# A change to a kernel

A Trainium2 kernel in raw Bass. Each change is traced through the code before it is run; then its result is given, and at the end why.

## The inputs

From the reference program:

~~~python
D_MODEL = 1024
BATCH = 1
SEQ = 1024
DEPTH = 1
GRID_W = 64
CTX_LEN = 256
MIX_DIM = D_MODEL
ATT_DIM = MIX_DIM // 2
CONV_DIM = MIX_DIM - ATT_DIM
HEAD_DIM = 64
N_HEADS = ATT_DIM // HEAD_DIM
NA_ROWS = 8
NA_COLS = 16
CONV_WIDTH = 31
D_FF = 4 * D_MODEL
IN_PROJ_DIM = 3 * ATT_DIM + 2 * CONV_DIM
N_MOD = 6
ROPE_BASE = 10000.0
EPS = 1e-6
MEM_LEN = 256
N_HEADS_MLA = 8
QK_NOPE_DIM = 64
QK_ROPE_DIM = 32
QK_HEAD_DIM = QK_NOPE_DIM + QK_ROPE_DIM
V_HEAD_DIM = 64
Q_LORA_RANK = 3 * D_MODEL // 8
KV_LORA_RANK = D_MODEL // 4
MLA_WIDTH = N_HEADS_MLA * V_HEAD_DIM
CONV_WIDTH_2 = D_MODEL // 2
CONV_K = 3
N_HEADS_MEM = 4
MEM_HEAD_DIM = 128
MEM_WIDTH = N_HEADS_MEM * MEM_HEAD_DIM
N_BRANCH = 3
Q_BLOCK = 128
IN_SIZES = (Q_LORA_RANK, KV_LORA_RANK, QK_ROPE_DIM,
            CONV_WIDTH_2, CONV_WIDTH_2, CONV_WIDTH_2,
            MEM_WIDTH,
            MLA_WIDTH, CONV_WIDTH_2, MEM_WIDTH,
            N_BRANCH * D_MODEL)
IN_WIDTH = sum(IN_SIZES)
def setup_inputs(seed=0):
    out = dict(first_inputs(seed))
    for name, value in second_inputs(seed + 1).items():
        if name != "x":
            out[name + "_2"] = value
    return out
def setup_inputs(seed=0):
    import zlib
    import numpy as np
    out = dict(_drawn_inputs(seed))
    spreads = {}
    factors = {'ctx': 2.682,
     'norm1_g': 8.0,
     'norm2_g': 5.147,
     'dw_bias': 8.0,
     'conv_ln_g': 8.0,
     'conv_ln_b': 8.0,
     'rpb': 6.693,
     'b_gate_2': 4.6,
     'q_norm_g_2': 8.0,
     'kv_norm_g_2': 7.921,
     'q_head_g_2': 8.0,
     'k_head_g_2': 8.0,
     'mem_norm_g_2': 8.0,
     'mem_q_g_2': 8.0,
     'mem_k_g_2': 8.0,
     'conv_b_2': 6.959}
    for name, (base, spread) in spreads.items():
        noise = np.random.default_rng([zlib.crc32(name.encode()), seed]).standard_normal(out[name].shape)
        drawn = base * np.exp(spread * noise) if base else spread * noise
        out[name] = __import__('jax').numpy.asarray(drawn.astype(out[name].dtype))
    for name, factor in factors.items():
        out[name] = (out[name] * factor).astype(out[name].dtype)
    return out
~~~

## The kernel

This version passes the check below. Parts that the changes do not touch are left out, as marked.

~~~python
from contextlib import ExitStack
import numpy as np
import concourse.bass as bass
from concourse import mybir
F32 = mybir.dt.float32
F32R = mybir.dt.float32r
I32 = mybir.dt.int32
ALU = mybir.AluOpType
ACT = mybir.ActivationFunctionType
AX = mybir.AxisListType.X
P = 128
T = 1024
TT = T // P
HALF = 512
D = 1024
KD = D // P
CTX = 256
EPS = 1e-6
W_GRID = 64
ROWS = T // W_GRID
HEADS = 8
HD = 64
NA_R, NA_C = 8, 16
TAPS = 31
# ... lines 25 to 30 left out
QK = 96
NOPE = 64
ROPE = 32
NQL, NKVL = 3, 2
MH = 4
EARLY_TAPS = 15
TABLE = 2 * W_GRID - 1
# ... lines 38 to 40 left out
for _name, _n in [("c", 16), ("b_ada", 48), ("norm1", 8), ("norm2", 8), ("final", 8), ("norm_2", 8),
                  ("memn", 8), ("ln_g", 4), ("ln_b", 4), ("dwb", 4), ("dww", 4 * TAPS), ("b_gate", 24),
                  ("qn", 3), ("kvn", 2), ("qh", 1), ("kh", 1), ("cw", 12), ("cb", 4), ("mq", 1), ("mk", 1),
                  ("invf", 1), ("sign", 1), ("khr", 1)]:
# ... lines 45 to 50 stand in the diff
N_UNITS = sum(n for _, n in STAGE_UNITS)
UNIT0 = {}
_at = 0
for _name, _n in STAGE_UNITS:
    UNIT0[_name] = _at
    _at += _n
ATTN_SPLIT = UNIT0["out1"] + 2
# ... lines 58 to 71 stand in the diff
        at = (nc.sbuf_base + 63) // 64 * 64
        return at, at + 43 * 1024 + 512
    base, arena = sbuf_map()
    def fixed(name, shape, offset, dt=F32):
        return nc.alloc_sbuf_tensor_at(name, [P, *shape], dt, offset=base + offset)
    def place(name, shape, kib, dt=F32):
        return nc.alloc_sbuf_tensor_at(name, [P, *shape], dt, offset=arena + int(kib * 1024))
    KIB = 1024
    w_raw = fixed("w_raw", [2, 1024], 0)
    w_hi = fixed("w_hi", [2, 1024], 8 * KIB, F32R)
    w_lo = fixed("w_lo", [2, 1024], 16 * KIB, F32R)
    tmp = fixed("tmp", [4, T], 24 * KIB)
# ... lines 84 to 91 stand in the diff
    a1, a1c, a2 = der[:, 64:72], der[:, 72:80], der[:, 80:88]
    silu_c = der[:, 88:104]
    qh_s, mq_s = der[:, 104:105], der[:, 105:106]
    one_col = der[:, 106:107]
    eps_col = der[:, 107:108]
# ... lines 97 to 100 left out
    ctx_sb = place("ctx_sb", [KD, CTX], 36)
    hc_hi = place("hc_hi", [KD, CTX], 44, F32R)
    hc_lo = place("hc_lo", [KD, CTX], 52, F32R)
# ... lines 104 to 126 left out
    x1 = place("x1", [KD, T], 128)
    h2_hi = place("h2_hi", [KD, T], 96, F32R)
    h2_lo = place("h2_lo", [KD, T], 32, F32R)
    ff_hi = place("ff_hi", [KD, T], 0, F32R)
    ff_lo = place("ff_lo", [KD, T], 64, F32R)
    q_h = place("q_h", [HEADS, T], 0)
    k_h = place("k_h", [HEADS, T], 64)
# ... lines 134 to 140 stand in the diff
    kv_lat = place("kv_lat", [NKVL, T], 128)
    k_pe = place("k_pe", [T], 136)
    cos2 = place("cos2", [T], 140)
    kvl_hi = place("kvl_hi", [NKVL, T], 144, F32R)
    kvl_lo = place("kvl_lo", [NKVL, T], 152, F32R)
# ... lines 146 to 153 left out
    hm_hi = place("hm_hi", [KD, CTX], 141, F32R)
    hm_lo = place("hm_lo", [KD, CTX], 149, F32R)
    m_k = place("m_k", [MH, CTX], 157)
    m_v = place("m_v", [2, HALF], 133)
    q_mem = place("q_mem", [MH, T], 0)
# ... lines 159 to 162 left out
    rs1_again = place("rs1_again", [T], 160)
    prob = nc.alloc_sbuf_tensor_at("prob", [P, 2, T], F32, offset=base + 24 * KIB)
    prob_t = nc.alloc_sbuf_tensor_at("prob_t", [P, 2, TT, P], F32, offset=base + 32 * KIB)
# ... lines 166 to 171 stand in the diff
        if tag in SHARED:
            name = f"{SHARED[tag][0]}_{what}"
        if name not in sems:
            sems[name] = nc.alloc_semaphore(name)
        return sems[name]
    def reach(e, name, value):
        tag, _, what = name.partition("_")
        if tag in SHARED:
            kind, before = SHARED[tag]
            value = value + sum(COUNTS.get(f"{t}_{what}", n) for t, n in before)
        e.wait_ge(sem(name), value)
    raw_loaded = [sem("raw_loaded_0"), sem("raw_loaded_1")]
    free = [sem("region_free_0"), sem("region_free_1")]
    unit_split, unit_done = sem("unit_split"), sem("unit_done")
    class Pos:
        def __init__(self):
            self.use = 0
            self.count = {}
# ... lines 190 to 192 left out
        def add(self, name, n=1):
# ... lines 194 to 198 left out
    def copy(e, dst, src, **kw):
        return e.activation(dst, src, ACT.Copy, **kw)
    def mm3(pe, dst, wh, wl, xh, xl, first, last):
        pe.matmul(dst, wh, xh, start=first, stop=False)
        pe.matmul(dst, wh, xl, start=False, stop=False)
        return pe.matmul(dst, wl, xh, start=False, stop=last)
    def project(pe, use, unit, xh, xl, nk, width=T, m=P, off=0, step=P, wait_k=None):
        r, s = use % 2, unit % 2
        pe.wait_ge(unit_split, unit + 1)
        wait_region(pe, use)
        for lo in range(0, width, HALF):
            n = min(HALF, width - lo)
            for k in range(nk):
                if wait_k is not None and lo == 0:
                    wait_k(k)
                w = slice(off + k * step, off + k * step + m)
                last = mm3(pe, region[0:m, r, lo:lo + n], w_hi[:, s, w], w_lo[:, s, w],
                           xh[:, k, lo:lo + n], xl[:, k, lo:lo + n], k == 0, k == nk - 1)
        return last
# ... lines 218 to 240 left out
    def project_tokens(pe, use, units, xh, xl, nk, tiles, cols, rhs):
        r = use % 2
        wait_region(pe, use)
        for i, t in enumerate(tiles):
            for k in range(nk):
                xs = slice(t * P, t * P + P)
                dst = region[:, r, i * cols:(i + 1) * cols]
                pe.matmul(dst, xh[:, k, xs], rhs(w_hi, k), start=(k == 0), stop=False)
# ... lines 249 to 254 stand in the diff
            for lo in range(0, width, HALF):
                n = min(HALF, width - lo)
# ... lines 257 to 259 left out
    class Chain:
        def __init__(self, e, name):
            self.e, self.s, self.n = e, sem(name), 0
# ... lines 263 to 266 left out
    def meet(e, pos, engines=2, wait=True):
        n = pos.add(f"meet{engines}")
        e.drain().then_inc(sem(f"stage_end_{engines}"), 1)
        if wait:
            reach(e, f"stage_end_{engines}", engines * n)
    def rms_act(e, ch, tag, src, nk, width, n, scale_from_ready=None, tmp=tmp, rs=3):
        for k in range(nk):
# ... lines 274 to 277 left out
            e.activation(tmp[:, k % 2, 0:width], src(k), ACT.Square).then_inc(sem(f"{tag}_sq"), 1)
        reach(e, f"{tag}_sqmm", nk)
        root_act(e, tag, tmp[:, rs, 0:width], aux[:, 0:width], n, eps_col)
    def root_act(e, tag, dst, src, n, eps):
        e.activation(dst, src, ACT.Sqrt, scale=1.0 / n, bias=eps).then_inc(sem(f"{tag}_root"), 1)
    def inverse_dve(e, tag, k, root):
        reach(e, f"{tag}_root", k)
        e.reciprocal(root, root).then_inc(sem(f"{tag}_rs"), 1)
        reach(e, f"{tag}_rs", k)
    def rms_pe(e, tag, nk, width, tmp=tmp):
        column_sums(e, tag, lambda k: tmp[:, k % 2], nk, width)
    def rms_dve(e, ch, tag, width, tmp=tmp, rs=3):
        inverse_dve(e, tag, 1, tmp[:, rs, 0:width])
    def norm_act(e, ch, tag, nk, width, hi, scale, bias, func=ACT.Identity, tmp=tmp):
        for k in range(nk):
            t = tmp[:, k % 2, 0:width]
            reach(e, f"{tag}_nm", k + 1)
# ... lines 295 to 301 stand in the diff
                            ALU.subtract).then_inc(sem(f"{tag}_lo"), 1)
# ... lines 303 to 309 stand in the diff
        reach(e, f"{tag}_lo", nk)
    def split_act(e, tag, k, dst, src):
        copy(e, dst, src).then_inc(sem(f"{tag}_hi"), 1)
# ... lines 313 to 346 left out
        for _ in range(N_ADA):
            pos.next_use()
        reach(e, "ada_tr", N_ADA)
        both = pv[:, 0, 0:32].rearrange("p (m two) -> p m two", two=2)
        ch(e.tensor_tensor(mod_x[:, 0:16], both[:, :, 0], sp_("b_ada", 16), ALU.add))
        ch(e.tensor_tensor(mod_c, both[:, :, 1], sp_("b_ada", 16), ALU.add))
        ch(e.scalar_tensor_tensor(out=a1, in0=mod_x[:, 8:16], scalar=1.0, in1=sp_("norm1", 8), op0=ALU.add, op1=ALU.mult))
        ch(e.scalar_tensor_tensor(out=a1c, in0=mod_c[:, 8:16], scalar=1.0, in1=sp_("norm1", 8), op0=ALU.add, op1=ALU.mult))
# ... lines 355 to 388 left out
        ch(e.scalar_tensor_tensor(out=a2, in0=mod_x[:, 32:40], scalar=1.0, in1=sp_("norm2", 8), op0=ALU.add, op1=ALU.mult))
# ... lines 390 to 443 left out
        def rotate(dst, src, done=None):
# ... lines 445 to 464 left out
        for _ in range(6):
# ... lines 466 to 482 left out
        def __init__(self, tag, heads, nkeys, bufs, score, v_of, store, bias=None, extra=None, beside_pe=None, beside_dve=None):
            self.beside_pe, self.beside_dve = beside_pe, beside_dve
            self.tag, self.n, self.nkeys, self.nkt = tag, heads * TT, nkeys, nkeys // P
            self.score, self.v_of, self.store, self.bias, self.extra = score, v_of, store, bias, extra
            self.split = min(self.nkt, 4)
            self.prob, self.prob_t = bufs
        def s(self, what):
            return sem(f"{self.tag}_{what}")
        def pe(self, e, pos):
            uses = {}
            def scores(i):
                use = uses[i] = pos.next_use()
                wait_region(e, use)
                self.score(e, i, region[:, use % 2]).then_inc(self.s("scored"), 1)
            def turn(i):
                reach(e, self.tag + "_prob", i + 1)
                if i:
                    reach(e, self.tag + "_pt_a", i)
                    if self.nkt > self.split:
                        reach(e, self.tag + "_pt_b", i)
                for b in range(self.nkt):
                    last = e.transpose(aux[:, b * P:(b + 1) * P], self.prob[:, i % 2, b * P:(b + 1) * P], ident[:])
                last.then_inc(self.s("turned"), 1)
            def values(i):
                reach(e, self.tag + "_pt_a", i + 1)
                if self.nkt > self.split:
                    reach(e, self.tag + "_pt_b", i + 1)
                if i >= 2:
                    reach(e, self.tag + "_stored", i - 1)
                if self.beside_pe:
                    self.beside_pe(e, i)
                for b in range(self.nkt):
                    last = e.matmul(pv[:, i % 2, 0:P], self.prob_t[:, i % 2, b], self.v_of(i, b),
                                    start=(b == 0), stop=(b == self.nkt - 1))
                last.then_inc(self.s("summed"), 1)
            for i in range(self.n + 3):
                if i < self.n:
                    scores(i)
                if 2 <= i < self.n + 2:
                    turn(i - 2)
                if i >= 3:
                    values(i - 3)
        def act(self, e, pos, ch):
            def exps(i):
                use = pos.next_use()
                src = self.prob[:, i % 2, 0:self.nkeys] if self.bias else region[:, use % 2, 0:self.nkeys]
                reach(e, self.tag + "_maxed", i + 1)
                if i >= 2:
                    reach(e, self.tag + "_turned", i - 1)
                if i >= 4:
                    reach(e, self.tag + "_stored", i - 3)
                e.activation(self.prob[:, i % 2, 0:self.nkeys], src, ACT.Exp, bias=neg_max[:, i % 4:i % 4 + 1],
                             accum_out=row_sum[:, i % 4:i % 4 + 1]).then_inc(self.s("prob"), 1)
                if not self.bias:
                    reach(e, self.tag + "_prob", i + 1)
                    e.sem_inc(free[use % 2], 1)
            def move(i):
                reach(e, self.tag + "_turned", i + 1)
                if i >= 2:
                    reach(e, self.tag + "_summed", i - 1)
                copy(e, self.prob_t[:, i % 2, 0:self.split], aux[:, 0:self.split * P].rearrange("p (b k) -> p b k", k=P))\
                    .then_inc(self.s("pt_a"), 1)
            for i in range(self.n + 2):
                if i >= 2:
                    move(i - 2)
                if i < self.n:
                    exps(i)
# ... lines 550 to 598 left out
        rows = slice(64 * (h % 2), 64 * (h % 2) + 64)
# ... lines 600 to 616 left out
        src, w = glu[:, j, k:k + T], sp_("dww", 1, j * TAPS + k)
# ... lines 618 to 623 left out
        tiles = HEADS * TT - 2
# ... lines 625 to 704 left out
    def out1_pe(e, pos):
        start_pair(e, pos, UNIT0["out1"], mix_hi, mix_lo, lambda k: reach(e, "lnn_lo", k - 3) if k >= 4 else None)
        for j in range(2, 8):
            use = pos.next_use()
            project(e, use, UNIT0["out1"] + j, mix_hi, mix_lo, KD).then_inc(unit_done, 1)
    def out1_dve(e, pos, ch):
        reach(e, "x_again", 16)
        for j in range(8):
            use = pos.next_use()
            e.wait_ge(unit_done, UNIT0["out1"] + j + 1)
            e.scalar_tensor_tensor(out=x1[:, j], in0=region[:, use % 2], scalar=mod_x[:, 16 + j:17 + j],
                                   in1=x1[:, j], op0=ALU.mult, op1=ALU.add).then_inc(free[use % 2], 1)
            e.wait_ge(free[use % 2], use // 2 + 1)
            if j:
# ... lines 719 to 721 left out
                e.tensor_tensor(tmp[:, 2], tmp[:, 2], tmp[:, j % 2], ALU.add).then_inc(sem("r2_acc"), 1)
    def out1_act(e, pos, ch):
        for j in range(8):
            use = pos.next_use()
            e.wait_ge(free[use % 2], use // 2 + 1)
# ... lines 727 to 739 stand in the diff
        with e.Fori(0, FF_GROUPS) as g:
# ... lines 741 to 743 left out
            def unit(n, xh, xl):
# ... lines 745 to 784 left out
    def mlp_dve(e, pos, ch):
        u0, c0 = UNIT0["mlp"], pos.use
        e.sem_inc(sem("nf_acc"), 1)
        with e.Fori(0, FF_GROUPS) as g:
# ... lines 789 to 792 left out
            for f in range(KD):
# ... lines 794 to 796 left out
                e.tensor_tensor(tmp[:, 2 + f % 2], tmp[:, f % 2], tmp[:, f % 2], ALU.mult).then_inc(sem("ff_sq"), 1)
# ... lines 798 to 800 left out
            for d in range(KD):
                e.wait_ge(unit_done, g * 16 + (u0 + KD + d + 1))
                e.scalar_tensor_tensor(out=x1[:, d], in0=region[:, d % 2], scalar=mod_x[:, 40 + d:41 + d],
                                       in1=x1[:, d], op0=ALU.mult, op1=ALU.add).then_inc(free[d % 2], 1)
                e.wait_ge(free[d % 2], g * 8 + (c0 + KD + d) // 2 + 1)
                if d:
                    for i in range(2):
# ... lines 808 to 810 left out
# ... lines 811 to 835 stand in the diff
        def sums(i):
            reach(e, "lat_sq", i + 1)
            for lo in range(0, T, HALF):
                dst = aux[:, lo:lo + HALF] if i < NQL else pv[:, lo // HALF]
                last = e.matmul(dst, ones[:], lat_sq[:, i % 2, lo:lo + HALF], start=(i in (0, NQL)), stop=(i in (NQL - 1, LATS - 1)))
            last.then_inc(sem("lat_mm"), 1)
        start_pair(e, pos, UNIT0["lat"], h2_hi, h2_lo, lambda k: reach(e, "n3_lo", k + 1))
        for j in range(2, 1 + LATS):
            use = pos.next_use()
            project(e, use, UNIT0["lat"] + j, h2_hi, h2_lo, KD).then_inc(unit_done, 1)
# ... lines 846 to 848 left out
    def lat_act(e, pos, ch):
        def table(which, dst):
            reach(e, "angle", which + 1)
            e.activation(dst[RR], tmp[RR, 2], ACT.Sin).then_inc(sem("table"), 1)
        use = pos.next_use()
# ... lines 854 to 857 left out
        for i in range(LATS):
# ... lines 859 to 861 left out
            copy(e, dst, region[:, use % 2]).then_inc(free[use % 2], 1)
# ... lines 863 to 865 left out
            e.activation(lat_sq[:, i % 2], dst, ACT.Square).then_inc(sem("lat_sq"), 1)
# ... lines 867 to 873 left out
        root_act(e, "rk", tmp[:, 2], pv[:].rearrange("p a b -> p (a b)"), P * NKVL, eps_col)
# ... lines 875 to 880 stand in the diff
        ch(e.tensor_copy(tmp[r, 0], pos_i[r]))
        ch(e.tensor_scalar(tmp[r, 0], tmp[r, 0], par[r, SMALL["invf"]:SMALL["invf"] + 1], None, ALU.mult))
# ... lines 883 to 905 left out
        ch(e.memset(cos2[0:NOPE], 1.0))
        ch(e.tensor_copy(cos2[QK:P], sin2[QK:P]))
# ... lines 908 to 992 stand in the diff
        for g in range(4):
            use = pos.next_use()
            last = project_tokens(e, use, None, kvl_hi, kvl_lo, NKVL, range(2 * g, 2 * g + 2), HALF,
# ... lines 996 to 1001 stand in the diff
# ... lines 1002 to 1008 left out
        for lo in (0, HALF):
# ... lines 1010 to 1106 left out
    def cv_dve(e, pos, ch):
        ch(e.memset(z_pad[:, 0:1], 0.0))
        ch(e.memset(z_pad[:, T + 1:T + 2], 0.0))
        for j in range(4):
# ... lines 1111 to 1116 left out
            e.tensor_tensor(z_pad[:, 1:T + 1], region[:, use % 2], tmp[:, 0], ALU.mult).then_inc(free[use % 2], 1)
            e.wait_ge(free[use % 2], use // 2 + 1)
            e.sem_inc(sem("cv_z"), 1)
# ... lines 1120 to 1125 left out
            e.tensor_tensor(tmp[:, 1], region[:, use % 2], tmp[:, 1], ALU.mult).then_inc(free[use % 2], 1)
# ... lines 1127 to 1131 left out
            e.tensor_tensor(tmp[:, 3], tmp[:, 1], tmp[:, 2], ALU.mult).then_inc(sem("cv_o"), 1)
# ... lines 1133 to 1142 stand in the diff
            u = UNIT0["mkv"] + 4 + 2 * p
            assert u % 2 == 0
# ... lines 1145 to 1147 left out
    def mv_act(e, pos):
        for p in range(2):
            use = pos.next_use()
            e.wait_ge(unit_done, UNIT0["mkv"] + 6 + 2 * p)
            copy(e, m_v[:, :, 256 * p:256 * p + 256],
                 region[:, use % 2, 0:512].rearrange("p (t c) -> p t c", c=256)).then_inc(free[use % 2], 1)
# ... lines 1154 to 1181 left out
    with nc.Block() as block:
# ... lines 1183 to 1210 left out
        def _(pool):
# ... lines 1212 to 1218 left out
            def split_range(a, b):
                with pool.Fori(a // 2, b // 2) as i:
                    for s in range(2):
                        pool.wait_ge(unit_done, i * 2 + (s - 1))
                        split(i, s)
            pool.memset(one_col, 1.0).then_inc(sem("consts"), 1)
            pool.memset(ones[:], 1.0).then_inc(sem("consts"), 1)
            pool.memset(ident[:], 0.0).then_inc(sem("consts"), 1)
            reach(pool, "consts", 3)
            pool.affine_select(out=ident[:], in_=ident[:], compare_op=ALU.not_equal, fill=1.0, base=0,
                               pattern=[[-1, P]], channel_multiplier=1).then_inc(sem("consts"), 1)
            split(0, 0)
            split(0, 1)
# ... lines 1232 to 1242 left out
        def _(act):
# ... lines 1244 to 1247 left out
            act.dma_start(ctx_sb[:], ctx_t).then_inc(sem("ctx_ld"), 16)
# ... lines 1249 to 1251 left out
            act.activation(silu_c, sp_("c", 16), ACT.Silu).then_inc(sem("silu_c"), 1)
# ... lines 1253 to 1264 left out
            act.dma_start(x1[:], x_t).then_inc(sem("x_again"), 16)
            act.dma_start(pos_i[RR], positions.partition_broadcast(P - NOPE)).then_inc(sem("pos_ld"), 16)
            turn_back_act(act, pos, "nt", mix_hi)
            ln_act(act, pos, ch)
# ... lines 1269 to 1288 stand in the diff
            meet(act, pos, 3)
# ... lines 1290 to 1308 left out
            meet(act, pos, 3)
# ... lines 1310 to 1316 stand in the diff
        @block.vector
        def _(dve):
# ... lines 1319 to 1321 left out
            rms_dve(dve, ch, "r1", T)
# ... lines 1323 to 1329 stand in the diff
            late_end_dve(dve, pos, ch)
            meet(dve, pos, 3)
            turn_back_dve(dve, pos, "nt", mix_hi, mix_lo)
# ... lines 1333 to 1351 stand in the diff
            mla.dve(dve, pos, ch)
# ... lines 1353 to 1360 left out
            meet(dve, pos, 3)
# ... lines 1362 to 1371 stand in the diff
            gate_dve(dve, pos, ch, "gm")
# ... lines 1373 to 1376 left out
            out2_dve(dve, pos, ch)
        @block.tensor
        def _(pe):
            pos = Pos()
            reach(pe, "consts", 4)
            rms_pe(pe, "r1", KD, T)
            reach(pe, "silu_c", 1)
            ada_pe(pe, pos)
            reach(pe, "r1_root", 1)
            rms_pe(pe, "rc", KD, CTX)
# ... lines 1387 to 1395 left out
            r2_pe(pe, pos)
# ... lines 1397 to 1405 stand in the diff
            gate_pe(pe, pos, "ga", "gattn", o_tok2)
# ... lines 1407 to 1430 left out
def _pad(a, width=1024):
# ... lines 1432 to 1434 left out
def _weight_units(a):
# ... lines 1436 to 1438 left out
    parts.append(np.stack([ub, ua], axis=1).reshape(8, P, 1024))
# ... lines 1440 to 1443 left out
    at = np.cumsum([0, 384, 256, 32, 512, 512, 512, 512, 512, 512, 512, 3072])
# ... lines 1445 to 1447 left out
    uq = a["w_uq_2"][0].reshape(384, HEADS, QK)
    uq = np.concatenate([uq, uq[:, :, 80:96], uq[:, :, 64:80]], axis=2).reshape(384, HEADS * P)
    uq = _blocks(uq, NQL, P)
    parts += [_pad(np.concatenate(list(uq[i:i + 2]), axis=-1))[None] for i in (0, 2, 4, 6)]
    ukv = a["w_ukv_2"][0].reshape(256, HEADS, 128)
    uk = np.concatenate([ukv[:, :, 0:64], np.zeros((256, HEADS, ROPE), np.float32)], axis=2).reshape(256, HEADS * QK)
    uk = _blocks(uk, NKVL, QK)
# ... lines 1455 to 1459 left out
        br = _blocks(w[0], 4, P)
# ... lines 1461 to 1466 left out
    parts.append(np.stack(cvs, axis=1).reshape(16, P, 1024))
    parts.append(branch(1, a["w_br_conv_2"]))
    mkv = a["w_mkv_2"][0].reshape(1024, MH, 2, P)
# ... lines 1470 to 1476 left out
def _small(a):
    rows = lambda v: np.concatenate([v.reshape(-1), np.zeros(P - v.size, np.float32)])[:, None]
# ... lines 1479 to 1482 left out
    qh, kh = a["q_head_g_2"].reshape(-1), a["k_head_g_2"].reshape(-1)
    c2 = np.stack([a["c"].reshape(KD, P), a["c_ctx"].reshape(KD, P)], axis=-1)
    cols = {
# ... lines 1486 to 1488 left out
        "ln_g": _features(a["conv_ln_g"][0]), "ln_b": _features(a["conv_ln_b"][0]), "dwb": _features(a["dw_bias"][0]),
# ... lines 1490 to 1496 stand in the diff
    }
    return np.ascontiguousarray(np.concatenate([cols[n] for n in SMALL], axis=1))
# ... lines 1499 to 1504 left out
    pos = np.stack([t // W_GRID, t % W_GRID]).astype(np.float32)
# ... lines 1506 to 1511 left out
    tiles = {v: t for t, v in reversed(list(enumerate(VARIANT)))}
# ... lines 1513 to 1524 left out
def kernel(**inputs):
# ... lines 1526 to 1541 left out
# ... lines 1542 to 1548 stand in the diff
    return got.transpose(1, 0, 2).reshape(D, T).T.reshape(1, T, D)
~~~

## The check

Each version is built for the chip and then run in the instruction-level simulator with its race detector on. The run must end, and the outputs must be finite and agree with the reference within bounds. A version can fail by a data race, a semaphore race, a deadlock, NaN or inf, wrong values, a read of memory that it has not written, or a refusal by the build. The simulator fills memory that was never written with NaN and refuses most reads of bytes that still belong to an earlier tile. The race detector takes semaphore waits and drains, with what follows from them, as order. Queue order serves between TensorE's matmuls and transposes, except in the row-tile case below; on another engine it does not order a compute instruction's write after an earlier compute instruction's read, whatever the distance. It also counts as data races, when nothing orders them, two engines on one PSUM bank and 32-partition quadrant, reads included; two matmuls from different row tiles of one tiling mode into one bank and quadrant; and two Pool instructions in which different Q7 cores both read or both write the same 16 partitions, the cores being counted from each operand's start partition. A wait on an engine's compute instruction covers its earlier compute instructions. Most reads of SBUF or PSUM bytes last written under another tensor's name are refused, padding included.

## Change 1, to the kernel above

~~~diff
--- before.py
+++ after.py
@@ -45,6 +45,7 @@
     SMALL[_name] = _at
     _at += _n
 N_SMALL = _at
+N_DERIVED = 144
 STAGE_UNITS = [("q", 4), ("k", 4), ("v", 4), ("u", 8), ("out1", 8), ("mlp", 16 * FF_GROUPS), ("lat", 6),
                ("uq", 4), ("uk", 3), ("uv", 1), ("gattn", 4), ("br0", 12), ("cv", 16), ("br1", 12),
                ("mkv", 8), ("qm", 4), ("gmem", 4), ("br2", 12), ("out2", 8)]
@@ -58,14 +59,12 @@
 KINDS = {
     "rms": [("r1", 8), ("rc", 8), ("lnv", 4), ("rm", 8)],
     "norm": [("n1", 8), ("nc", 8), ("lnn", 4), ("n2", 8), ("n3", 8), ("nq", 3), ("nk", 2), ("nm", 8)],
-    "head": [("hq", 8), ("hk", 8), ("mk", 4), ("qm", 4)],
     "att": [("na", 64), ("mla", 64), ("ma", 32)],
     "gate": [("ga", 4), ("gm", 4)],
     "branch": [("br0", 8), ("br1", 8), ("br2", 8)],
 }
 SHARED = {tag: (kind, stages[:i]) for kind, stages in KINDS.items() for i, (tag, _) in enumerate(stages)}
-COUNTS = {f"{tag}_{what}": 1 for tag, _ in KINDS["rms"] for what in ("root", "rs")} | {f"br{b}_part": 4 for b in range(3)} \
-    | {"hq_part": 4, "hk_part": 5}
+COUNTS = {f"{tag}_{what}": 1 for tag, _ in KINDS["rms"] for what in ("root", "rs")} | {f"br{b}_part": 4 for b in range(3)}
 def build(nc, x_t, ctx_t, mem_t, w_ada, w_ada_late, units, small, rope_c, rope_s, rpb_pad, mask, positions, out, x_spill,
           rs_spill):
     def sbuf_map():
@@ -84,8 +83,8 @@
     ident = fixed("ident", [P], 40 * KIB)
     ones = fixed("ones", [P], 40 * KIB + 512)
     par = fixed("par", [N_SMALL], 41 * KIB)
-    der = fixed("der", [256], 41 * KIB + (4 * N_SMALL + 31) // 32 * 32)
-    assert 4 * N_SMALL + 32 + 1024 <= 2560
+    der = fixed("der", [N_DERIVED], 41 * KIB + (4 * N_SMALL + 31) // 32 * 32)
+    assert 4 * N_SMALL + 32 + 4 * N_DERIVED <= 2 * KIB
     def sp_(name, n=1, k=0):
         return par[:, SMALL[name] + k:SMALL[name] + k + n]
     mod_x, mod_c = der[:, 0:48], der[:, 48:64]
@@ -134,7 +133,7 @@
     v2 = place("v2", [TT, HALF], 128)
     q_lat = place("q_lat", [NQL, T], 0)
     lat_sq = place("lat_sq", [2, T], 12)
-    rs1 = place("rs1", [T], 20)
+    rs1 = place("rs1", [T // 4], 20)
     ql_hi = place("ql_hi", [NQL, T], 64, F32R)
     ql_lo = place("ql_lo", [NQL, T], 76, F32R)
     k_turned = place("k_turned", [T], 92)
@@ -166,6 +165,7 @@
     region = nc.alloc_psum_tensor("region", [P, 2, T], F32)
     aux = nc.alloc_psum_tensor("aux", [P, T], F32)
     pv = nc.alloc_psum_tensor("pv", [P, 2, HALF], F32)
+    pv_flat = pv[:].rearrange("p a b -> p (a b)")
     sems = {}
     def sem(name):
         tag, _, what = name.partition("_")
@@ -249,6 +249,16 @@
                 pe.matmul(dst, xl[:, k, xs], rhs(w_hi, k), start=False, stop=False)
                 last = pe.matmul(dst, xh[:, k, xs], rhs(w_lo, k), start=False, stop=(k == nk - 1))
         return last
+    QTR = T // 4
+    def packed_sums(pe, dst, src, rows=P):
+        for q in range(4):
+            last = pe.matmul(dst[32 * q:32 * q + 32], ones[0:rows, 0:32], src[:, q * QTR:(q + 1) * QTR], start=True, stop=True)
+        return last
+    def spread(pe, dst, packed):
+        for q in range(4):
+            pick = ident[:, 32 * q:32 * q + 1].broadcast_to([P, P])
+            last = pe.matmul(dst[:, q * QTR:(q + 1) * QTR], pick, packed, start=True, stop=True)
+        return last
     def column_sums(pe, tag, src, nk, width, rows=P, ready=None):
         for k in range(nk):
             reach(pe, f"{tag}_sq", k + 1)
@@ -295,7 +305,7 @@
             e.activation(t, t, func, scale=scale(k), bias=bias(k) if bias else 0.0).then_inc(sem(f"{tag}_af"), 1)
             reach(e, f"{tag}_af", k + 1)
             copy(e, hi[:, k, 0:width], t).then_inc(sem(f"{tag}_hi"), 1)
-    def norm_dve(e, ch, tag, nk, width, src, hi, lo, tmp=tmp, rs=3):
+    def norm_dve(e, ch, tag, nk, width, src, hi, lo, tmp=tmp, rs=None):
         def low(k):
             reach(e, f"{tag}_hi", k + 1)
             e.tensor_tensor(lo[:, k, 0:width], tmp[:, k % 2, 0:width], hi[:, k, 0:width].bitcast(F32),
@@ -303,7 +313,8 @@
         for k in range(nk):
             if k >= 2:
                 reach(e, f"{tag}_lo", k - 1)
-            e.tensor_tensor(tmp[:, k % 2, 0:width], src(k), tmp[:, rs, 0:width], ALU.mult).then_inc(sem(f"{tag}_nm"), 1)
+            e.tensor_tensor(tmp[:, k % 2, 0:width], src(k), (tmp[:, 3] if rs is None else rs)[:, 0:width], ALU.mult)\
+                .then_inc(sem(f"{tag}_nm"), 1)
             if k:
                 low(k - 1)
         low(nk - 1)
@@ -727,13 +738,11 @@
             if j >= 3:
                 reach(e, "r2_acc", j - 2)
             e.activation(tmp[:, j % 2] if j else tmp[:, 2], x1[:, j], ACT.Square).then_inc(sem("r2_sq"), 1)
-    def sum_pe(e, src, dst):
-        for lo in range(0, T, HALF):
-            last = e.matmul(dst(lo), ones[:], src[:, lo:lo + HALF], start=True, stop=True)
-        return last
     def r2_pe(e, pos):
         reach(e, "r2_acc", KD - 1)
-        sum_pe(e, tmp[:, 2], lambda lo: aux[:, lo:lo + HALF]).then_inc(sem("r2_sqmm"), 1)
+        packed_sums(e, aux[:, 0:QTR], tmp[:, 2]).then_inc(sem("r2_sqmm"), 1)
+        reach(e, "r2_rs", 1)
+        spread(e, pv_flat, tmp[:, 3, 0:QTR]).then_inc(sem("r2_spread"), 1)
     def mlp_pe(e, pos):
         u0, c0 = UNIT0["mlp"], pos.use
         assert c0 % 2 == 0 and u0 % 2 == 0
@@ -811,25 +820,27 @@
                         e.tensor_tensor(tmp[:, 2 + i], tmp[:, 2 + i], tmp[:, i], ALU.add).then_inc(sem("nf_acc"), 1)
             reach(e, "nf_acc", g * 14 + 15)
         pos.use += 16 * FF_GROUPS
+    nf_a, nf_b = tmp[:, 3, 0:QTR], tmp[:, 3, QTR:2 * QTR]
     def nf_pe(e, pos):
         reach(e, "nf_acc", 14 * FF_GROUPS + 1)
-        sum_pe(e, tmp[:, 2], lambda lo: aux[:, lo:lo + HALF]).then_inc(sem("nf_sqmm"), 1)
-        sum_pe(e, tmp[:, 3], lambda lo: pv[:, lo // HALF]).then_inc(sem("nf_sqmm"), 1)
+        packed_sums(e, aux[:, 0:QTR], tmp[:, 2]).then_inc(sem("nf_sqmm"), 1)
+        packed_sums(e, aux[:, HALF:HALF + QTR], tmp[:, 3]).then_inc(sem("nf_sqmm"), 1)
+        reach(e, "nf_rs", 1)
+        spread(e, pv_flat, nf_b).then_inc(sem("nf_spread"), 1)
     def nf_dve(e, pos, ch):
-        reach(e, "nf_sqmm", 1)
-        e.tensor_scalar(tmp[:, 0], aux[:], 1.0 / D, EPS, ALU.mult, ALU.add).then_inc(sem("nf_a"), 1)
+        reach(e, "nf_sqmm", 2)
+        e.tensor_scalar(nf_a, aux[:, 0:QTR], 1.0 / D, EPS, ALU.mult, ALU.add).then_inc(sem("nf_a"), 1)
         reach(e, "nf_a", 1)
-        reach(e, "nf_sqmm", 2)
-        e.scalar_tensor_tensor(out=tmp[:, 3], in0=tmp[:, 0], scalar=EPS * D, in1=pv[:].rearrange("p a b -> p (a b)"),
+        e.scalar_tensor_tensor(out=nf_b, in0=nf_a, scalar=EPS * D, in1=aux[:, HALF:HALF + QTR],
                                op0=ALU.mult, op1=ALU.add).then_inc(sem("nf_b"), 1)
-        inverse_dve(e, "nf", 1, tmp[:, 3])
-        reach(e, "rs1_root", 1)
+        inverse_dve(e, "nf", 1, nf_b)
+        reach(e, "nf_spread", 1)
     def nf_act(e, pos, ch):
         reach(e, "nf_acc", 14 * FF_GROUPS + 1)
         e.dma_start(x_spill, x1[:]).then_inc(sem("spill"), 16)
         reach(e, "nf_b", 1)
-        e.activation(tmp[:, 3], tmp[:, 3], ACT.Sqrt, scale=1.0 / D).then_inc(sem("nf_root"), 1)
-        e.activation(rs1[:], tmp[:, 0], ACT.Sqrt).then_inc(sem("rs1_root"), 1)
+        e.activation(nf_b, nf_b, ACT.Sqrt, scale=1.0 / D).then_inc(sem("nf_root"), 1)
+        e.activation(rs1[:], nf_a, ACT.Sqrt).then_inc(sem("rs1_root"), 1)
     RR = slice(NOPE, P)
     LATS = NQL + NKVL
     def lat_pe(e, pos):
@@ -875,6 +886,7 @@
         norm_act(e, ch, "nk", NKVL, T, kvl_hi, lambda k: sp_("kvn", 1, k), None)
     def lat_dve(e, pos, ch):
         r = RR
+        reach(e, "rs1_root", 1)
         ch(e.reciprocal(rs1[:], rs1[:]))
         e.sem_inc(sem("rs1_ready"), 1)
         reach(e, "pos_ld", 16)
@@ -908,85 +920,113 @@
         inverse_dve(e, "rq", 1, tmp[:, 3])
         norm_dve(e, ch, "nq", NQL, T, lambda k: q_lat[:, k], ql_hi, ql_lo)
         inverse_dve(e, "rk", 1, tmp[:, 2])
-        norm_dve(e, ch, "nk", NKVL, T, lambda k: kv_lat[:, k], kvl_hi, kvl_lo, rs=2)
+        norm_dve(e, ch, "nk", NKVL, T, lambda k: kv_lat[:, k], kvl_hi, kvl_lo, rs=tmp[:, 2])
+    class Head:
+        def __init__(self, unit, off, last_of_unit, x, nk, m, rows, made, dst, finish, ready=None, before=None):
+            self.unit, self.off, self.last_of_unit, self.x, self.nk, self.m = unit, off, last_of_unit, x, nk, m
+            self.rows, self.made, self.dst, self.finish, self.ready, self.before = rows, made, dst, finish, ready, before
     class Heads:
-        def __init__(self, tag, units, x, nk, per_unit, heads, m, rows, from_psum, width, rs, ready=None):
-            self.tag, self.units, self.x, self.nk, self.per_unit, self.m = tag, UNIT0[units], x, nk, per_unit, m
-            self.heads, self.rows, self.from_psum, self.width, self.rs = heads, rows, from_psum, width, rs
-            self.ready = ready
-        def last_of_unit(self, h):
-            return h % self.per_unit == self.per_unit - 1 or h == self.heads - 1
-        def pe(self, e, pos):
-            tag, rows, width, m = self.tag, self.rows, self.width, self.m
+        def __init__(self, tag, heads, width, scale):
+            self.tag, self.heads, self.width, self.scale_at = tag, heads, width, scale
+            self.packed = width == T
+        def pe(self, e, pos, meanwhile=None):
+            tag, width = self.tag, self.width
             def sums(h):
                 reach(e, f"{tag}_sq", h + 1)
-                if h or tag != "hq":
-                    reach(e, f"{tag}_root", h)
-                for lo in range(0, width, HALF):
-                    n = min(HALF, width - lo)
-                    last = e.matmul(aux[:, lo:lo + n], ones[0:rows], tmp[0:rows, 2 + h % 2, lo:lo + n],
-                                    start=True, stop=True)
+                if h >= 2:
+                    reach(e, f"{tag}_root", h - 1)
+                rows, bank = self.heads[h].rows, (h % 2) * HALF
+                src = tmp[0:rows, 2 + h % 2]
+                if self.packed:
+                    last = packed_sums(e, aux[:, bank:bank + QTR], src, rows)
+                else:
+                    last = e.matmul(aux[:, bank:bank + width], ones[0:rows], src[:, 0:width], start=True, stop=True)
                 last.then_inc(sem(f"{tag}_ss"), 1)
-            for h in range(self.heads):
+            def spread_scale(h):
+                if self.packed:
+                    reach(e, f"{tag}_rs", h + 1)
+                    if h:
+                        reach(e, f"{tag}_sc", h)
+                    spread(e, pv_flat, self.scale_at[:, h % 2]).then_inc(sem(f"{tag}_spread"), 1)
+            for h, head in enumerate(self.heads):
                 use = pos.next_use()
-                last = project(e, use, self.units + h // self.per_unit, *self.x, self.nk, width=width, m=m,
-                               off=(h % self.per_unit) * self.nk * m, step=m,
-                               wait_k=(lambda k: self.ready(e, k)) if self.ready and h == 0 else None)
-                last.then_inc(unit_done if self.last_of_unit(h) else sem(f"{tag}_part"), 1)
+                last = project(e, use, head.unit, *head.x, head.nk, width=width, m=head.m, off=head.off, step=head.m,
+                               wait_k=(lambda k: head.ready(e, k)) if head.ready else None)
+                last.then_inc(unit_done if head.last_of_unit else sem(f"{tag}_part"), 1)
                 if h:
                     sums(h - 1)
-            sums(self.heads - 1)
+                if h >= 2:
+                    spread_scale(h - 2)
+            n = len(self.heads)
+            sums(n - 1)
+            spread_scale(n - 2)
+            if meanwhile:
+                meanwhile()
+            spread_scale(n - 1)
         def act(self, e, pos, ch):
-            tag, rows, width = self.tag, self.rows, self.width
+            tag, width = self.tag, self.width
             parts = 0
-            def scale(h):
+            packed_width = QTR if self.packed else width
+            def root(h):
                 reach(e, f"{tag}_ss", h + 1)
                 if h >= 2:
-                    reach(e, f"{tag}_sc", h - 1)
-                root_act(e, tag, self.rs[:, h % 2, 0:width], aux[:, 0:width], rows, eps_col)
-            for h in range(self.heads):
+                    reach(e, f"{tag}_spread" if self.packed else f"{tag}_sc", h - 1)
+                bank = (h % 2) * HALF
+                root_act(e, tag, self.scale_at[:, h % 2], aux[:, bank:bank + packed_width], self.heads[h].rows, eps_col)
+            for h, head in enumerate(self.heads):
                 use = pos.next_use()
-                if self.last_of_unit(h):
-                    e.wait_ge(unit_done, self.units + h // self.per_unit + 1)
+                if head.last_of_unit:
+                    e.wait_ge(unit_done, head.unit + 1)
                 else:
                     parts += 1
                     reach(e, f"{tag}_part", parts)
                 if h >= 2:
-                    reach(e, f"{tag}_sc", h - 1)
                     reach(e, f"{tag}_ss", h - 1)
-                n = self.from_psum
-                s = min(n, rows)
-                copy(e, tmp[0:n, h % 2, 0:width], region[0:n, use % 2, 0:width]).then_inc(free[use % 2], 1)
+                if head.before:
+                    head.before(e, h)
+                copy(e, head.dst[0:head.made], region[0:head.made, use % 2, 0:width]).then_inc(free[use % 2], 1)
                 e.wait_ge(free[use % 2], use // 2 + 1)
-                e.activation(tmp[0:s, 2 + h % 2, 0:width], tmp[0:s, h % 2, 0:width], ACT.Square).then_inc(sem(f"{tag}_sq"), 1)
-                if h + 1 < self.heads:
-                    scale(h)
-            scale(self.heads - 1)
-        def dve(self, e, pos, ch, dst, gain, table=None):
-            tag, width = self.tag, self.width
-            for h in range(self.heads):
+                s = min(head.made, head.rows)
+                e.activation(tmp[0:s, 2 + h % 2, 0:width], head.dst[0:s], ACT.Square).then_inc(sem(f"{tag}_sq"), 1)
+                if h:
+                    root(h - 1)
+            root(len(self.heads) - 1)
+        def dve(self, e, pos, ch):
+            tag = self.tag
+            def finish(h):
+                if self.packed:
+                    reach(e, f"{tag}_spread", h + 1)
+                rs = pv_flat if self.packed else self.scale_at[:, h % 2]
+                self.heads[h].finish(e, ch, self.heads[h].dst, rs)
+                e.sem_inc(sem(f"{tag}_sc"), 1)
+            for h in range(len(self.heads)):
                 pos.next_use()
-                inverse_dve(e, tag, h + 1, self.rs[:, h % 2, 0:width])
-                e.scalar_tensor_tensor(out=dst[:, h, 0:width], in0=tmp[:, h % 2, 0:width], scalar=gain,
-                                       in1=self.rs[:, h % 2, 0:width], op0=ALU.mult, op1=ALU.mult)\
-                    .then_inc(sem(f"{tag}_sc"), 1)
-                reach(e, f"{tag}_sc", h + 1)
-                if table is not None:
-                    ch(e.tensor_tensor(dst[:, h], dst[:, h], table, ALU.mult))
-    rs_h = place("rs_h", [2, T], 128)
-    q_heads = Heads("hq", "uq", (ql_hi, ql_lo), NQL, 2, HEADS, P, QK, P, T, rs_h,
-                    ready=lambda e, k: reach(e, "nq_lo", k + 1))
-    k_heads = Heads("hk", "uk", (kvl_hi, kvl_lo), NKVL, 3, HEADS, QK, QK, NOPE, T, rs_h,
-                    ready=lambda e, k: reach(e, "nk_lo", k + 1))
-    def hk_act(e, pos, ch):
-        for i in range(2):
-            e.activation(tmp[NOPE:QK, 2 + i], k_pe[NOPE:QK], ACT.Square).then_inc(sem("kpe_sq"), 1)
-        reach(e, "kpe_sq", 2)
-        k_heads.act(e, pos, ch)
-    def hk_dve(e, pos, ch):
-        for i in range(2):
-            ch(e.tensor_copy(tmp[RR, i], k_turned[RR]))
-        k_heads.dve(e, pos, ch, k_h, sp_("kh"))
+                inverse_dve(e, tag, h + 1, self.scale_at[:, h % 2])
+                if h:
+                    finish(h - 1)
+            finish(len(self.heads) - 1)
+    def scaled(gain, rows=P):
+        def finish(e, ch, dst, rs):
+            ch(e.scalar_tensor_tensor(out=dst[0:rows], in0=dst[0:rows], scalar=gain[0:rows], in1=rs[0:rows],
+                                      op0=ALU.mult, op1=ALU.mult))
+        return finish
+    def q_finish(e, ch, dst, rs):
+        scaled(qh_s)(e, ch, dst, rs)
+        ch(e.tensor_tensor(dst, dst, cos2[:], ALU.mult))
+    def k_finish(e, ch, dst, rs):
+        scaled(sp_("kh"), NOPE)(e, ch, dst, rs)
+        ch(e.tensor_tensor(dst[RR], k_turned[RR], rs[RR], ALU.mult))
+    def k_before(e, h):
+        e.activation(tmp[NOPE:QK, 2 + h % 2], k_pe[NOPE:QK], ACT.Square).then_inc(sem("kpe_sq"), 1)
+    head_scale = place("head_scale", [2, QTR], 160)
+    qk_heads = Heads("hd", [
+        Head(UNIT0["uq"] + h // 2, (h % 2) * NQL * P, h % 2 == 1, (ql_hi, ql_lo), NQL, P, QK, P, q_h[:, h], q_finish,
+             ready=(lambda e, k: reach(e, "nq_lo", k + 1)) if h == 0 else None) for h in range(HEADS)
+    ] + [
+        Head(UNIT0["uk"] + h // 3, (h % 3) * NKVL * QK, h % 3 == 2 or h == HEADS - 1, (kvl_hi, kvl_lo), NKVL, QK, QK, NOPE,
+             k_h[:, h], k_finish, ready=(lambda e, k: reach(e, "nk_lo", k + 1)) if h == 0 else None,
+             before=k_before if h < 2 else None) for h in range(HEADS)
+    ], T, head_scale)
     def uv_pe(e, pos):
         e.wait_ge(unit_split, UNIT0["uv"] + 1)
         s = UNIT0["uv"] % 2
@@ -996,6 +1036,7 @@
                                   lambda w, k: w[:, s, k * HALF:(k + 1) * HALF])
             last.then_inc(unit_done if g == 3 else sem("uv_part"), 1)
     def uv_act(e, pos, ch):
+        reach(e, "hd_sc", 2 * HEADS - 1)
         for g in range(4):
             use = pos.next_use()
             if g < 3:
@@ -1133,10 +1174,13 @@
             reach(e, "cv_hi", j + 1)
             e.tensor_tensor(o_lo[:, j], tmp[:, 3], o_hi[:, j].bitcast(F32), ALU.subtract).then_inc(sem("cv_lo"), 1)
         reach(e, "cv_lo", 4)
-    rs_m = place("rs_m", [2, T], 137)
-    mk_heads = Heads("mk", "mkv", (hm_hi, hm_lo), KD, 1, MH, P, P, P, CTX, place("rs_mk", [2, CTX], 161),
-                     ready=lambda e, k: reach(e, "nm_lo", k + 1))
-    qm_heads = Heads("qm", "qm", (h2_hi, h2_lo), KD, 1, MH, P, P, P, T, rs_m)
+    mem_scale = place("mem_scale", [2, QTR], 161)
+    mk_heads = Heads("mk", [
+        Head(UNIT0["mkv"] + h, 0, True, (hm_hi, hm_lo), KD, P, P, P, m_k[:, h], scaled(sp_("mk")),
+             ready=(lambda e, k: reach(e, "nm_lo", k + 1)) if h == 0 else None) for h in range(MH)], CTX, mem_scale)
+    qm_heads = Heads("qm", [
+        Head(UNIT0["qm"] + h, 0, True, (h2_hi, h2_lo), KD, P, P, P, q_mem[:, h], scaled(mq_s)) for h in range(MH)],
+        T, mem_scale)
     def mv_pe(e, pos):
         for p in range(2):
             use = pos.next_use()
@@ -1269,20 +1313,18 @@
             meet(act, pos, 3)
             out1_act(act, pos, ch)
             reach(act, "r2_sqmm", 1)
-            root_act(act, "r2", tmp[:, 3], aux[:], D, eps_col)
+            root_act(act, "r2", tmp[:, 3, 0:QTR], aux[:, 0:QTR], D, eps_col)
             norm_act(act, ch, "n2", KD, T, h2_hi, lambda k: a2[:, k:k + 1], lambda k: mod_x[:, 24 + k:25 + k])
             mlp_act(act, pos, ch)
             nf_act(act, pos, ch)
             norm_act(act, ch, "n3", KD, T, h2_hi, lambda k: both_g[:, k:k + 1], None)
             lat_act(act, pos, ch)
             reach(act, "rs1_ready", 1)
-            act.dma_start(rs_spill, rs1[0:1]).then_inc(sem("rs1_spill"), 16)
-            reach(act, "rs1_spill", 16)
+            for q in range(4):
+                act.dma_start(rs_spill[q:q + 1], rs1[32 * q:32 * q + 1]).then_inc(sem("rs1_spill"), 16)
+            reach(act, "rs1_spill", 64)
             meet(act, pos)
-            q_heads.act(act, pos, ch)
-            meet(act, pos)
-            hk_act(act, pos, ch)
-            meet(act, pos)
+            qk_heads.act(act, pos, ch)
             uv_act(act, pos, ch)
             meet(act, pos, 3)
             mla.act(act, pos, ch)
@@ -1310,7 +1352,7 @@
             gate_act(act, pos, ch, "gm", "gmem")
             meet(act, pos, 3)
             act.dma_start(x3[:], x_spill).then_inc(sem("x3_ld"), 16)
-            act.dma_start(rs1_again[:], rs_spill.rearrange("a t -> (a t)").partition_broadcast(P)).then_inc(sem("x3_ld"), 16)
+            act.dma_start(rs1_again[:], rs_spill.rearrange("q t -> (q t)").partition_broadcast(P)).then_inc(sem("x3_ld"), 16)
             branch_act(act, pos, ch, 2)
             meet(act, pos, 3)
             out2_act(act, pos, ch)
@@ -1323,7 +1365,7 @@
             ada_dve(dve, pos, ch)
             rms_dve(dve, ch, "rc", CTX, rs=2)
             norm_dve(dve, ch, "n1", KD, T, lambda k: x_sb[:, k], h_hi, h_lo)
-            norm_dve(dve, ch, "nc", KD, CTX, lambda k: ctx_sb[:, k], hc_hi, hc_lo, rs=2)
+            norm_dve(dve, ch, "nc", KD, CTX, lambda k: ctx_sb[:, k], hc_hi, hc_lo, rs=tmp[:, 2])
             proj1_dve(dve, pos, ch)
             meet(dve, pos, 3)
             na.dve(dve, pos, ch)
@@ -1333,19 +1375,17 @@
             ln_dve(dve, pos, ch)
             meet(dve, pos, 3)
             out1_dve(dve, pos, ch)
-            rms_dve(dve, ch, "r2", T)
-            norm_dve(dve, ch, "n2", KD, T, lambda k: x1[:, k], h2_hi, h2_lo)
+            rms_dve(dve, ch, "r2", QTR)
+            reach(dve, "r2_spread", 1)
+            norm_dve(dve, ch, "n2", KD, T, lambda k: x1[:, k], h2_hi, h2_lo, rs=pv_flat)
             mlp_dve(dve, pos, ch)
             nf_dve(dve, pos, ch)
-            norm_dve(dve, ch, "n3", KD, T, lambda k: x1[:, k], h2_hi, h2_lo)
+            norm_dve(dve, ch, "n3", KD, T, lambda k: x1[:, k], h2_hi, h2_lo, rs=pv_flat)
             for _ in range(6):
                 pos.next_use()
             lat_dve(dve, pos, ch)
             meet(dve, pos)
-            q_heads.dve(dve, pos, ch, q_h, qh_s, cos2[:])
-            meet(dve, pos)
-            hk_dve(dve, pos, ch)
-            meet(dve, pos)
+            qk_heads.dve(dve, pos, ch)
             for _ in range(4):
                 pos.next_use()
             meet(dve, pos, 3)
@@ -1362,10 +1402,10 @@
             rms_dve(dve, ch, "rm", CTX)
             norm_dve(dve, ch, "nm", KD, CTX, lambda k: mem_sb[:, k], hm_hi, hm_lo)
             meet(dve, pos, 3)
-            mk_heads.dve(dve, pos, ch, m_k, sp_("mk"))
+            mk_heads.dve(dve, pos, ch)
             pos.next_use(), pos.next_use()
             meet(dve, pos, 3)
-            qm_heads.dve(dve, pos, ch, q_mem, mq_s)
+            qm_heads.dve(dve, pos, ch)
             meet(dve, pos, 3)
             mem_att.dve(dve, pos, ch)
             meet(dve, pos, 3)
@@ -1397,9 +1437,7 @@
             mlp_pe(pe, pos)
             nf_pe(pe, pos)
             lat_pe(pe, pos)
-            q_heads.pe(pe, pos)
-            k_heads.pe(pe, pos)
-            uv_pe(pe, pos)
+            qk_heads.pe(pe, pos, meanwhile=lambda: uv_pe(pe, pos))
             meet(pe, pos, 3)
             mla.pe(pe, pos)
             meet(pe, pos, 3)
@@ -1490,7 +1528,7 @@
         "dww": a["dw_kernel"][0].reshape(TAPS, 4, P).transpose(2, 1, 0).reshape(P, 4 * TAPS),
         "b_gate": _features(a["b_gate_2"][0]), "qn": _features(a["q_norm_g_2"][0]), "kvn": _features(a["kv_norm_g_2"][0]),
         "qh": rows(np.concatenate([qh, qh[80:96], qh[64:80]])),
-        "kh": rows(np.concatenate([kh[0:NOPE], np.ones(P - NOPE, np.float32)])),
+        "kh": rows(kh),
         "khr": rows(np.concatenate([np.zeros(NOPE, np.float32), kh[NOPE:], kh[NOPE:]])),
         "cw": a["conv_w_2"][0].reshape(3, 4, P).transpose(2, 1, 0).reshape(P, 12), "cb": _features(a["conv_b_2"][0]),
         "mq": rows(a["mem_q_g_2"]), "mk": rows(a["mem_k_g_2"]), "invf": inv_col, "sign": sign_col,
@@ -1542,7 +1580,7 @@
     args = [nc.dram_tensor(n, v.shape, mybir.dt.from_np(v.dtype), kind="ExternalInput").ap() for n, v in arrays.items()]
     out = nc.dram_tensor("out_t", (P, KD, T), F32, kind="ExternalOutput").ap()
     spill = nc.dram_tensor("x_spill", (P, KD, T), F32).ap()
-    rs_spill = nc.dram_tensor("rs_spill", (1, T), F32).ap()
+    rs_spill = nc.dram_tensor("rs_spill", (4, T // 4), F32).ap()
     build(nc, *args, out, spill, rs_spill)
     r = _run(nc, [arrays], core_ids=[0])
     got = r.results[0]["out_t"]
~~~

### Trace

1. The hunks, in order.
- `der` shrinks to 144 columns.
- KINDS loses "head"; `hq_part`/`hk_part` counts go.
- `rs1` becomes [256].
- `pv_flat` views both `pv` banks.
- `packed_sums` writes four 32-partition quadrants of one bank; `spread` multiplies a broadcast `ident` column by a packed tile.
- `norm_dve` takes `rs` as an operand.
- `r2_pe`, `nf_*`: packed sums in `aux`, spread into `pv_flat`; semaphores `r2_spread`, `nf_spread`.
- `lat_dve` waits `rs1_root`.
- `Head`/`Heads`: one stage "hd" of 16 heads, dst scaled in place, `head_scale` at 160 KiB.
- `uv_act` waits `hd_sc` 15.
- `mk`, `qm` share `mem_scale` at 161 KiB.
- ACT: four `rs1_spill` DMAs, two meets removed; DVE likewise.
- PE runs `uv_pe` as `meanwhile`.
- Host: `kh`, `rs_spill` (4, 256).

2. Sizes. N_SMALL sums to 308; 1232 + 32 + 576 = 1840 ≤ 2048. The highest printed `der` column is 107; lines 97 to 100 are left out.

3. Helpers. Output partitions start at 0/32/64/96 with M = 32; K is 128 or 96, all from partition 0, so no second row tile is addressed. Each matmul has `start=True, stop=True`, nothing accumulates, and clearing the written-bits leaves data alone. `spread` picks row 32q of `packed` into columns 256q..256q+255: tokens match `src[:, q*QTR:(q+1)*QTR]`. All 128 partitions of `packed` are written, so no NaN enters. Whether the builder accepts a step-0 stationary operand: the Trainium skill does not say; left open.

4. r2. PE: `r2_acc` 7, sums, `r2_sqmm`; ACT root into `tmp[:, 3, 0:QTR]`; DVE reciprocal, `r2_rs`; PE spread; DVE `reach(dve, "r2_spread", 1)`. "r2" is not in KINDS["rms"], so values are plain. `pv` was last read before `meet(…, 3)`. Chain complete.

5. nf. `nf_a` overwrites `tmp[:, 3, 0:256]`, which the second `packed_sums` reads; `reach(e, "nf_sqmm", 2)` precedes the write. `nf_b` takes `aux[:, 512:768]` as its one PSUM input. The spread overwrites `pv`, last read by n2 on DVE, covered by `nf_rs`, a later DVE instruction. `lat_pe` accumulates into `pv` after its projections, which wait `n3_lo` 1..8; `n3_lo` 8 follows the last `nm` read. Can ACT's `rs1` root still read `nf_a` when `tmp[:, 3]` is rewritten? `lat_dve` now opens with `reach(e, "rs1_root", 1)`, and n3 touches only `tmp[:, 0..1]`. Closed.

6. Spill. Four DMAs, 16 each, one wait at 64; no intermediate value is awaited. `rs_spill[q]` gets tokens 256q onward, so "(q t)" restores token order.

7. Meets. ACT and DVE each keep one `meet(…)` of two engines at this place; the counts agree.

8. hd for deadlock. PE order: proj0, proj1, sums0, proj2, sums1, spread0, …, proj15, sums14, spread13, sums15, spread14, uv, spread15.
- ACT trip h: copy h, square h, root(h−1). root(h−1) needs `ss` h and `spread` h−2 (spread(h−3), PE trip h−1).
- spread(h) needs `rs` h+1 and `sc` h. DVE: inverse h, finish(h−1). finish(h−1) needs spread(h−1), which needs inverse(h−1) and finish(h−2), both earlier on DVE.
- Middle, h = 8: PE trip 8 spread6 needs root6 (ACT trip 7, needing sums6 and spread4, both issued). No cycle.
- Tail: spread14 needs `sc` 14; finish14 follows, `sc` = 15 releases `uv_act`. finish14 sits after inverse15, needing root15, needing sums15 and spread13; root15 precedes `uv_act`. uv drains, spread15, finish15.
- `hd_part`: 4 + 5 increments, awaited one by one, all from PE.

9. PSUM banks in hd. root(h) reads `aux` bank h%2; sums(h+2) waits `root` h+1. `pv`: spread(h) waits `sc` h, finish(h) waits `spread` h+1. Before spread0, ACT's "rk" root read `pv`, covered through root0 and `rs` 1. sums0 waits `hd_sq` 1, a later ACT instruction than the "rq" root of `aux`. `head_scale[h%2]`: root(h) waits spread(h−2), which follows inverse(h−2).

10. Aliases. `k_h` at 64..96 KiB covers `ql_hi` (64..76), `ql_lo` (76..88) and `k_turned` (92..96). The copy to `k_h[:, 0]` waits on proj8, which covers all q projections. `k_h[:, 7]` spans 92..96 KiB, the bytes of `k_turned`. `k_finish` for every k head reads `k_turned[RR]` and writes `dst[RR]`. Heads 0..6 write 64..92, clear of it. ACT's copy for head 7 writes rows 0:64 only, disjoint from RR. Head 7 reads `k_turned[64:128]`, then writes the same bytes as `k_h` in one instruction, element for element, as the last reader. The read sees bytes last written as `k_turned`. The writer of `k_turned` is in the omitted lines. `q_h` covers `q_lat`, `lat_sq`, `rs1`; all readers finish before the meet, the spill being awaited at 64.

11. `k_before`. It runs on trips h = 8, 9 and writes `tmp[64:96, 2 + h%2]`. Readers of those bytes: sums(h−2) with rows 96, closed by `reach(ss, h − 1)` just above. Earlier writer: square(h−2) on ACT, rows 0:96, covered by `sq` → sums → `ss`. The removed `reach(e, "kpe_sq", 2)` goes: sums(8) waits `hd_sq` 9 from the Square issued after it on the same engine, and a wait covers earlier instructions. Its neighbours touch other bytes: the copy writes `k_h`, the square rows 0:64. Rows 64:96 then persist for heads 10..15. The square at h = 0 overwrites `tmp[:, 2]` only after the meet.

12. `uv_act` writes `v2` at 128..144 KiB: `kv_lat`, `k_pe`, `cos2`. `cos2` is last read in finish7, `k_pe` on trip 9; the `sc` 15 wait comes after finish14, which follows root15 by step 8, covering both. finish15 reads only `k_h`, `k_turned`, `pv`, `par`. `sem_inc(sc)` is a completion signal only if `ch` waits; lines 263 to 266 are omitted.

13. Operands and values. In `scaled`, in0 and scalar start at partition 0, in1 is PSUM. `tensor_tensor(dst[RR], k_turned[RR], rs[RR])` has one SBUF and one PSUM input, both at 64. Old k result: rows 0:64 × kh × rs, rows RR × 1 × rs; the new one is equal. q: rows 96 squared, divisor 96, unchanged.

14. mk (width 256, unpacked). `aux` columns 0:256 and 512:768; root(h) waits `sc` h−1; finish needs no spread. `mem_scale[:, s]` is 256 wide. `m_k` 157..161 KiB abuts `mem_scale` 161..163. qm follows a three-engine meet and reuses `mem_scale` under the same name. In-place `q_mem`: ACT's square read precedes DVE's write through `sq`, `ss`, root. Tags are unshared, so the counts start at zero.

15. Weighing. No cycle, unordered access or wrong value follows from the printed lines. The riskiest new access is the `v2` write over `cos2` and `k_pe`, closed by `reach(e, "hd_sc", 2 * HEADS - 1)`; next is `k_before`, closed by `reach(e, f"{tag}_ss", h - 1)`. Residual risks, none certain: refusal of the broadcast stationary operand, a race in omitted lines, a name check at `k_h[:, 7]`. The version is expected to pass.

Verdict before the run: it passes the check (chance of passing: 66 in 100).

### Result

The version passed the check.

## Why change 1 passed

A near version failed with a data race:

~~~text
PsumBankConflict: PSUM bank conflict (core 0): PE WRITE(pv) and the earlier PE WRITE(pv) both use PSUM bank 6, partitions 0-31, and nothing orders them: the earlier instruction is PE instruction #3229 and engine PE is only synchronized with PE instructions through #3228. PSUM collision: two Tensor Engine matmuls from different row tiles (stationary operands at SBUF partitions 0 and 32, tiling mode 32x128) write the same PSUM bank quadrant (partitions 0-127 and 0-127) without ordering. The PE array runs different row tiles of one tiling mode concurrently; on trn2 this is NRT error 1004 (PSUM_COLLISION) at 4 or more fp32 columns per matmul and silently wrong sums at 1-2 columns.
[cut]
~~~

From that version to this one:

~~~diff
--- before.py
+++ after.py
@@ -84,5 +84,4 @@
     ones = fixed("ones", [P], 40 * KIB + 512)
     par = fixed("par", [N_SMALL], 41 * KIB)
-    pick = fixed("pick", [P], 43 * KIB)
     der = fixed("der", [N_DERIVED], 41 * KIB + (4 * N_SMALL + 31) // 32 * 32)
     assert 4 * N_SMALL + 32 + 4 * N_DERIVED <= 2 * KIB
@@ -258,6 +257,6 @@
     def spread(pe, dst, packed):
         for q in range(4):
-            r = slice(32 * q, 32 * q + 32)
-            last = pe.matmul(dst[:, q * QTR:(q + 1) * QTR], pick[r], packed[r], start=True, stop=True)
+            pick = ident[:, 32 * q:32 * q + 1].broadcast_to([P, P])
+            last = pe.matmul(dst[:, q * QTR:(q + 1) * QTR], pick, packed, start=True, stop=True)
         return last
     def column_sums(pe, tag, src, nk, width, rows=P, ready=None):
@@ -1269,10 +1268,6 @@
             pool.memset(one_col, 1.0).then_inc(sem("consts"), 1)
             pool.memset(ones[:], 1.0).then_inc(sem("consts"), 1)
-            pool.memset(pick[:], 0.0).then_inc(sem("consts"), 1)
             pool.memset(ident[:], 0.0).then_inc(sem("consts"), 1)
-            reach(pool, "consts", 4)
-            for q in range(4):
-                pool.memset(pick[32 * q:32 * q + 1], 1.0).then_inc(sem("consts"), 1)
-                reach(pool, "consts", 5 + q)
+            reach(pool, "consts", 3)
             pool.affine_select(out=ident[:], in_=ident[:], compare_op=ALU.not_equal, fill=1.0, base=0,
                                pattern=[[-1, P]], channel_multiplier=1).then_inc(sem("consts"), 1)
@@ -1424,5 +1419,5 @@
         def _(pe):
             pos = Pos()
-            reach(pe, "consts", 9)
+            reach(pe, "consts", 4)
             rms_pe(pe, "r1", KD, T)
             reach(pe, "silu_c", 1)
~~~

The new `spread` helper was the likeliest place to break. It issues four back-to-back matmuls into `dst[:, q * QTR:(q + 1) * QTR]` of `pv_flat` with no wait between them. QTR is 256 fp32 columns and a bank holds 512, so q = 0, 1 share one bank and q = 2, 3 the other, each writing partitions 0-127.

The near version multiplied `pick[r]` by `packed[r]` with `r = slice(32 * q, 32 * q + 32)`. These are 32-row tiles starting at partitions 0, 32, 64 and 96. Its message matches: stationary operands at partitions 0 and 32, mode 32x128, bank 6 of `pv`, likely q = 0 and q = 1.

The deciding rule comes from the check and the message: queue order serves between TensorE matmuls and transposes except across row tiles of one tiling mode that write one bank and quadrant. The Trainium skill, "PSUM — Partial Sum Buffer", agrees: different row tiles may not use one bank at once, and software must order them.

This version uses `pick = ident[:, 32 * q:32 * q + 1].broadcast_to([P, P])` against the whole `packed`. All four matmuls contract 128 rows from partition 0 in the same row tile, so queue order suffices. `packed_sums` keeps its stationary operand at partition 0 and writes a different output quadrant each time, which that page allows for column tiles. A chip run of the step-0 stationary operand: not run.

The trace in hindsight. Step 3 decided it: "K is 128 or 96, all from partition 0, so no second row tile is addressed" closes the collision that the near version hit. Step 2 added wrongly: the printed names sum to 292, not 308, so the assert reads 1168 + 32 + 576 = 1776 ≤ 2048, and its conclusion still holds. Step 13's "in1 is PSUM" fails for the mk heads, whose `rs` is `self.scale_at[:, h % 2]` in SBUF; it starts at partition 0 like the other operands, so nothing breaks. Steps 2, 10 and 12 rested on left-out lines: the remaining `der` slices, the writer of `k_turned`, and whether `ch` waits before `sem_inc`. The pass settles them for the simulator. It also settles that the build accepts the broadcast stationary operand and that `k_h[:, 7]` over `k_turned` draws no name refusal. Step 15 ranked the `v2` write as the riskiest access; the recorded failure lay in `spread`.

To carry over. When a change adds back-to-back matmuls that write one PSUM bank and quadrant, check the start partition and row count of their operands. Operands of one tiling mode that start at different 32-partition offsets are different row tiles and need a wait, an explicit drain, or separate banks or quadrants; full-height operands from partition 0 are ordered by the TensorE queue.
